# A change to a kernel

A Trainium2 kernel in Tile. Each change is traced through the code before it is run; then its result is given, and at the end why.

## The inputs

From the reference program:

~~~python
D_MODEL = 1024
BATCH = 1
SEQ = 256
DEPTH = 2
GRID_W = 64
CTX_LEN = 256
N_MIXERS = 2
NORM_EPS = 1e-6
RW_HEAD = 64
RW_HEADS = D_MODEL // RW_HEAD
DECAY_LORA = 64
AAA_LORA = 64
GATE_LORA = 128
LNX_EPS = 64e-5
DA_HEADS = 8
DA_HEAD = D_MODEL // (2 * DA_HEADS)
QBLOCK = 128
ROPE_BASE = 10000.0
ROPE_FREQS = DA_HEAD // 4
N_GROUPS = 4
EXPERTS_PER_GROUP = 8
TOP_K_IN_GROUP = 2
D_EXPERT = D_MODEL // 4
kernel_name = 'hybrid_rwkv7_diffattn_hmoe_prefix_dit'
~~~

The reference program's inputs, by name, type and shape:

~~~text
x: float32 [1, 256, 1024]
c: float32 [1, 1024]
ctx: float32 [1, 256, 1024]
c_ctx: float32 [1024]
norm1_g: float32 [2, 1024]
norm2_g: float32 [2, 1024]
w_mod: float32 [2, 1024, 6144]
b_mod: float32 [2, 6144]
rw_mu: float32 [1, 6, 1024]
rw_w_rkv: float32 [1, 3, 1024, 1024]
rw_w0: float32 [1, 2, 1024]
rw_w1: float32 [1, 2, 1024, 64]
rw_w2: float32 [1, 2, 64, 1024]
rw_a0: float32 [1, 2, 1024]
rw_a1: float32 [1, 2, 1024, 64]
rw_a2: float32 [1, 2, 64, 1024]
rw_g1: float32 [1, 1024, 128]
rw_g2: float32 [1, 128, 1024]
rw_k_k: float32 [1, 1024]
rw_k_a: float32 [1, 1024]
rw_r_k: float32 [1, 16, 64]
rw_lnx_g: float32 [1, 1024]
rw_lnx_b: float32 [1, 1024]
rw_w_o: float32 [1, 1024, 1024]
da_w_qkv: float32 [1, 1024, 3072]
da_q_norm_g: float32 [1, 64]
da_k_norm_g: float32 [1, 64]
da_lam_q1: float32 [1, 64]
da_lam_k1: float32 [1, 64]
da_lam_q2: float32 [1, 64]
da_lam_k2: float32 [1, 64]
da_subln_g: float32 [1, 128]
da_w_o: float32 [1, 1024, 1024]
moe_router_g: float32 [2, 1024, 4]
moe_router_g_b: float32 [2, 4]
moe_router_e: float32 [2, 4, 1024, 8]
moe_router_e_b: float32 [2, 4, 8]
moe_w_gate: float32 [2, 4, 8, 1024, 256]
moe_w_up: float32 [2, 4, 8, 1024, 256]
moe_w_down: float32 [2, 4, 8, 256, 1024]
~~~

## The kernel

This version passes the check below. Parts that the changes do not touch are left out, as marked.

~~~python
import math
from contextlib import ExitStack
import numpy as np
import concourse.bass as bass
import concourse.tile as tile
from concourse import mybir
F32 = mybir.dt.float32
F32R = mybir.dt.float32r
BF16 = mybir.dt.bfloat16
I32 = mybir.dt.int32
AF = mybir.ActivationFunctionType
OP = mybir.AluOpType
AX = mybir.AxisListType
PSUM = bass.MemoryType.PSUM
P = 128
D = 1024
KT = D // P
NC_ = 256
T = 512
CH = 64
NCH = T // CH
# ... lines 22 to 90 left out
def _rope():
# ... lines 92 to 99 left out
    for r in range(P):
        j = r % 64
        ax, hf, f = j // 32, (j % 32) // 16, j % 16
# ... lines 103 to 106 left out
STATIC = (2, 6)
CST = {}
SCAN_CST = ("mgk0", "mgk1", "qm", "eye", "smask")
def _consts():
# ... lines 111 to 142 left out
    for which in range(2):
        off = 0
        out = []
        for n, v in c.items():
# ... lines 147 to 151 left out
            out.append(v)
        parts.append(np.concatenate(out, 1))
    return parts
_consts()
AT_POS = dict(
    core=[16, 22, 29, 34, 34, 39],
    next=[4, 5, 11, 15, 18],
# ... lines 159 to 226 left out
c7 d7 c7 d7 c7 d7 y7 w c7 d7 c7 d7 y7 w c7 d7 c7 d7 y7 w y7*2 c7 w d7 c7*2 d7*2 y7 w c7 d7 c7 d7 y7 w c7 d7 c7 d7 y7
w c7 d7 c7 d7 c7 d7 y7 w c7 d7 c7 d7 y7 w c7 d7 c7 d7 y7 w y7*2 c7 w d7 c7 d7 y7 w c7 d7 c7 d7 y7 w c7*2 d7*2 y7*3 w
n7*3 w n7*2 w n7 w n7 w*2 n7 w*2 n7*2 w n7*2 w n7*2 w*2
"""
def scan_order():
    for w in SCAN.split():
        n, _, m = w.partition("*")
        for _ in range(int(m or 1)):
# ... lines 235 to 241 stand in the diff
        two = [([(0, 64), (1, 64)], 0), ([(6, 64), (7, 64)], 256)]
        four = [([(2 + i, 32) for i in range(4)], 128)] + [([(8 + 4 * j + i, 32) for i in range(4)], 384 + 128 * j)
                                                          for j in range(6)]
    else:
        big = [([(2 + i, 96), (30 + i, 32)], 128 + 128 * i) for i in range(2)]
        two = [([(0, 64), (1, 64)], 0)] + [([(4 + 2 * i, 64), (5 + 2 * i, 64)], 384 + 128 * i) for i in range(5)]
        four = [([(14 + 4 * j + i, 32) for i in range(4)], 1024 + 128 * j) for j in range(4)]
    kinds = dict(A=big, P=two, Q=four)
    return [kinds[c].pop(0) for c in ORDER[layer]]
def expert_loads(layer):
    return [(r, c) for es, _ in expert_units(layer) for c in range(3) for r, _ in es]
class Ring:
    def __init__(self):
        self.got, self.todo, self.pools = {}, [], []
    def third(self, dtype=F32):
        self.pools.append(self.pools.pop(0))
        pool, tag, bufs = self.pools[-1]
        return pool.tile([P, 2048], dtype, name="ring", tag=tag, bufs=bufs)
# ... lines 260 to 266 left out
class Prog:
# ... lines 268 to 275 left out
    def cst(self, n):
        i, o, w = CST[n]
        return (self.consts2 if i else self.consts)[:, o:o + w]
    def vec(self, n, p):
        return self.vecs[:, VEC[n] + p:VEC[n] + p + 1]
    def gemv_bank(self, *a, **k):
        for _ in self.gemv_steps(*a, **k):
            pass
    def gemv_steps(self, layer, b, wpool, pspool, spool, tags=(("gv_ps", 1), ("gv_pm", 1)), wb=2, cut=1,
# ... lines 285 to 295 left out
        for i, (k, u) in enumerate(steps):
            nxt = load(i + 1) if i + 1 < len(steps) else None
            for g in range(4):
                nc.tensor.matmul(ps[32 * g:32 * g + 32, u * n:(u + 1) * n], self.cst_c[:, k, :], w[:, g, :],
                                 start=(i == 0), stop=(k == 7), skip_group_check=True)
# ... lines 301 to 303 left out
        nc.scalar.copy(rows, ps)
        yield
        pm = pspool.tile([P, 4, 4, 2], F32, name="gv_pm", tag=tags[1][0], bufs=tags[1][1])
        for s in range(4):
            nc.tensor.matmul(pm[:, s].rearrange("p g r -> p (g r)"), rows[:, s * P:(s + 1) * P],
                             self.cst("sel"), start=True, stop=True)
# ... lines 310 to 379 left out
    def rwkv(self):
        tc, nc, A = self.tc, self.nc, self.A
        with ExitStack() as es:
# ... lines 383 to 400 left out
            xp = self.es.enter_context(tc.tile_pool(name="xp", bufs=1, side="right"))
# ... lines 402 to 404 left out
    def open_stream(self, pool):
        self.xp = pool
        self.X = [pool.tile([P, KT, NC_], F32, name=f"X{s}", tag=f"X{s}") for s in range(2)]
# ... lines 408 to 411 left out
    def rwkv_features(self):
# ... lines 413 to 415 left out
        with ExitStack() as es:
            fa = es.enter_context(tc.tile_pool(name="f_a", bufs=1))
            pp = es.enter_context(tc.tile_pool(name="f_ps", bufs=2, space=PSUM))
            xT = fa.tile([P, KT, T], F32, name="xT")
            nc.sync.dma_start(xT, A["xT"])
            ss = pp.tile([P, T], F32, name="ss", tag="ss", bufs=1)
# ... lines 422 to 424 left out
                nc.tensor.matmul(ss, self.cst("ones"), sq, start=(k == 0), stop=(k == 7))
# ... lines 426 to 479 left out
    def rwkv_scan_body(self):
# ... lines 481 to 483 left out
        ident = self.cst("ident")
        HS = (slice(0, 64), slice(64, 128))
        with ExitStack() as es:
            sb = es.enter_context(tc.tile_pool(name="s_sb", bufs=1))
            ps = es.enter_context(tc.tile_pool(name="s_ps", bufs=1, space=PSUM))
# ... lines 489 to 498 left out
            EP = sb.tile([P, 2, 2, NCH, CH + 1], F32, name="EP")
# ... lines 500 to 547 left out
            def feats(p, st, first=False):
# ... lines 549 to 556 left out
                at2 = sb.tile([P, 2, T], F32, name="at", tag="at", bufs=1)
# ... lines 558 to 566 left out
                def sides(z):
                    ep, em = EP[:, z, 0], EP[:, z, 1]
# ... lines 569 to 725 left out
                    t = ps.tile([P, 4, P], F32, name="tp", tag="g", bufs=3)
# ... lines 727 to 758 left out
            def solve(p, st):
# ... lines 760 to 765 left out
                X = sb.tile([P, T], F32, name="X", tag="X", bufs=1).rearrange("p (t c) -> p t c", c=16)
# ... lines 767 to 771 left out
                hf = (slice(0, 16), slice(16, 32))
# ... lines 773 to 810 left out
                tp = ps.tile([P, 16, 32], F32, name="tl", tag="sv", bufs=1)
# ... lines 812 to 829 left out
                xp = ps.tile([P, 2, NCH, 32], F32, name="xp", tag="sv", bufs=1)
# ... lines 831 to 882 left out
                py = st["py"] = ps.tile([P, T], F32, name="py", tag="py", bufs=1)
# ... lines 884 to 954 left out
                    o = ps.tile([P, T], F32, name="po", tag="mm", bufs=1)
# ... lines 956 to 990 left out
        for j, (s, _) in enumerate(segs):
# ... lines 992 to 997 left out
    def normed(self, layer, segs, TT, ss, lt, lp, pool, sc, tag, *rtag):
        nc, X, h2 = self.nc, self.X, self.h2
# ... lines 1000 to 1004 left out
            nc.tensor.transpose(lp[:, i, :], ls[:, i * P:(i + 1) * P], self.cst("ident")[0:36, 0:36])
# ... lines 1006 to 1021 left out
    def out_proj(self, zs, wname, layer, segs, gname, TT, load_res, ks=range(KT)):
        tc, nc, A, X = self.tc, self.nc, self.A, self.X
        m2 = self.modcols(layer, 2)
        with ExitStack() as es:
            es.enter_context(tc.manual_schedule(engines=ENGINES))
            wp = es.enter_context(tc.tile_pool(name="o_w", bufs=3))
            sp = es.enter_context(tc.tile_pool(name="o_s", bufs=2))
            pp = es.enter_context(tc.tile_pool(name="o_ps", bufs=2, space=PSUM))
# ... lines 1030 to 1039 left out
            ss = pp.tile([P, TT], F32, name="o_ss", bufs=1)
            lt = pp.tile([36, TT], F32, name="lt", bufs=1)
            lp = pp.tile([P, TT // P, 36], F32, name="lp", bufs=1)
            sqs = [None] * KT
            wf = None
            def sums(p):
                nc.tensor.matmul(ss, self.cst("ones"), sqs[p], start=(p == 0), stop=(p == 7))
            def logits(p):
                for j, (s, cs) in enumerate(segs):
                    nc.tensor.matmul(lt[:, cs], wf[:, j, p, :], X[s][:, p, :], start=(p + j == 0), stop=(p == 7),
                                     skip_group_check=True)
            for p in range(KT):
# ... lines 1052 to 1057 left out
                sqs[p] = sp.tile([P, TT], F32, name="o_sq", tag="sq", bufs=3)
# ... lines 1059 to 1070 left out
    def attention(self):
        tc, nc, A = self.tc, self.nc, self.A
        X = self.X
        ident = self.cst("ident")
        li = 0.8 - 0.6 * math.exp(-0.3)
        ring = self.ring
        segs = ((0, slice(0, NC_)), (1, slice(NC_, T)))
        lat = slice(NC_, T)
        with ExitStack() as es:
# ... lines 1080 to 1082 left out
            with ExitStack() as es2:
                es2.enter_context(tc.manual_schedule(engines=ENGINES))
                pp = es2.enter_context(tc.tile_pool(name="a_ps", bufs=1, space=PSUM))
                sp = es2.enter_context(tc.tile_pool(name="a_s", bufs=1))
# ... lines 1087 to 1101 left out
                    nc.tensor.matmul(lp, self.cst("ones")[0:64, :], pr, start=True, stop=True)
# ... lines 1103 to 1218 left out
                def norm_o(h, f):
                    if h < 0:
                        return
                    so = st[h]["so"]
# ... lines 1223 to 1226 left out
                def core(h):
# ... lines 1228 to 1232 left out
                    def scores(qt):
                        s = d["s"] = pp.tile([P, 2, T], F32, name="scp", tag="sc")
                        for m in range(2):
                            ms = slice(64 * m, 64 * m + 64)
# ... lines 1237 to 1252 left out
                    def flip(qt):
                        tp = pp.tile([P, 4, P], F32, name="atp", tag="atp")
                        for kt in range(4):
                            nc.tensor.transpose(tp[:, kt, :], es[qt, 0][:, kt * P:(kt + 1) * P], ident)
                        nc.scalar.copy(AT[:, qt], tp)
# ... lines 1258 to 1272 left out
                    av = pp.tile([P, 2, P], F32, name="av", tag="av")
                    ot = sp.tile([P, 2, P], F32, name="ot", tag="ot", bufs=2)
                    so = d["so"] = sp.tile([P, 2], F32, name="so", tag="so", bufs=2)
# ... lines 1276 to 1280 left out
                    for qt in range(2):
                        nc.scalar.activation(ot[:, qt, :], av[:, qt, :], AF.Copy, scale=rz[:, qt, 0:1])
                        o2 = sp.tile([P, P], F32, name="o2", tag="o2")
                        nc.scalar.activation(o2, ot[:, qt, :], AF.Square, accum_out=so[:, qt:qt + 1])
                    yield
                    for qt in range(2):
                        nc.vector.tensor_scalar(ot[:, qt, :], ot[:, qt, :], so[:, qt:qt + 1], None, op0=OP.mult)
                    yield
                    zp = pp.tile([P, 2, P], F32, name="zp", tag="av")
                    for qt in range(2):
                        nc.tensor.transpose(zp[:, qt, :], ot[:, qt, :], ident)
                    z = sp.tile([P, NC_], F32, name="z", tag="z")
                    nc.scalar.activation(z, zp.rearrange("p a t -> p (a t)"), AF.Copy, scale=sg)
                    nc.scalar.copy(ZH[:, h, :], z)
                    nc.vector.tensor_tensor(ZL[:, h, :], z, ZH[:, h, :].bitcast(F32), OP.subtract)
                    yield
                def at(*gens):
                    for i in range(40):
                        for g, pos in gens:
                            for _ in range(pos.count(i)):
                                next(g, None)
# ... lines 1302 to 1311 left out
                def out_steps():
                    for hs in (range(5), (5,), (6,), (7,)):
                        for c, h in ((c, h) for c in range(4) for h in hs):
                            if h == 0:
                                ops[c] = pp.tile([P, 2, NC_], F32, name="o_prj", tag=("prj", "prj", "sw", "ss")[c],
                                                 bufs=(2, 2, 1, 1)[c])
                            for i in range(2):
                                os = slice(i * 1024 + h * P, i * 1024 + h * P + P)
                                w = (whi[12 + c][:, os], wlo[12 + c][:, os])
                                for n, (x, y) in enumerate(((0, 0), (0, 1), (1, 0))):
                                    nc.tensor.matmul(ops[c][:, i, :], w[x], (ZH[:, h, :], ZL[:, h, :])[y],
                                                     start=(h + i + n == 0), stop=(h == 7 and n == 2),
                                                     skip_group_check=True)
                            yield
                rs = self.rs3
                sg3 = [split(c, q) for q in range(4) for c in range(3)]
                def parts(n):
                    for _ in range(n):
                        for _ in sg3.pop(0):
                            pass
                parts(3)
# ... lines 1333 to 1338 stand in the diff
                    rows_b(k)
                    if k < 6:
                        rows_a(k + 2)
                    rows_c(k)
                    if k < 6:
                        parts(1 + k % 2)
                    if k == 0:
                        smalls()
                    if k == 6:
                        lam()
                    for _, f in ways:
                        f(k)
                ZH = self.xp.tile([P, KT, NC_], F32R, name="ZH", tag="X0")
                for which in (1, 0):
                    drawn(0, which, ways[1 - which][0])
                for i in range(2):
                    nc.vector.tensor_copy(V1s[0][:, i, :], ways[2 + i][0])
                cores = [core(h) for h in range(8)]
                AP = AT_POS
                for h in range(7):
                    c = cores[h]
                    gens = [(c, AP["core"])]
                    if h > 0:
                        gens.insert(0, (cores[h - 1], AP["next"]))
                    gens.append((turned(h), AP["turned"]))
                    g = h // 2
                    if h % 2 == 0:
                        gens.append((vals(g, 2), AP["val"]))
                        if h < 6:
                            gens.append((splits([3 * g + 3]), AP["splitk"]))
                            gens.append((splits([3 * g + 4]), AP["splitv"]))
                        else:
                            gens.append((splits([1], "o"), AP["splitv"]))
                    else:
                        gens.append((vals(g + 1, 0), AP["val"]))
                        gens.append((splits([3 * g + 5]), AP["splitk"]))
                        if h == 5:
                            gens.append((splits([0], "o"), AP["splitv"]))
                    gens.append((proj(h + 1), AP["proj"]))
                    at(*gens)
                op = out_steps()
                at((cores[6], AP["next7"]), (turned(7), AP["turned7"]),
# ... lines 1381 to 1387 left out
                ss = pp.tile([P, NC_], F32, name="o_ss", tag="atp")
                rt = pp.tile([P, 2, T], F32, name="rt", tag="sc")
# ... lines 1390 to 1393 left out
                for c in range(4):
                    next(op)
                    for p in (2 * c, 2 * c + 1):
                        x = X[1][:, p, :]
# ... lines 1398 to 1401 left out
                        nc.tensor.matmul(ss, self.cst("ones"), sq, start=(p == 0), stop=(p == 7))
                        nc.tensor.matmul(lt, wf[:, 0, p, :], x, start=(p == 0), stop=(p == 7))
                ring.more(8)
                H2 = self.xp.tile([P, KT, NC_], F32, name="H2", tag="H0")
                self.h2 = lambda k: H2[:, k, :]
                self.normed(1, segs, NC_, ss, lt, rt[:, 1, 0:72].rearrange("p (i e) -> p i e", e=36), sp, sc,
                            ("sq", 2), "n4", "q_rs")
    def open_ring(self):
        tc, nc, A = self.tc, self.nc, self.A
        pool = self.es.enter_context(tc.tile_pool(name="ring", bufs=8, side="right"))
# ... lines 1412 to 1418 left out
        for j, n in enumerate(("tri", "ones")):
            nc.gpsimd.tensor_copy(self.trR[:, j], self.cst(n))
# ... lines 1421 to 1423 left out
        ring = self.ring = Ring()
        ring.pools = [(pool, "ring", 8)] * 8
# ... lines 1426 to 1428 left out
        def experts(layer, n=32):
            return [(load, (layer, r, c), A["wexp"][layer, r, :, c * 2048:(c + 1) * 2048])
                    for r, c in expert_loads(layer) if r < n]
        ring.todo = experts(0, STATIC[0]) + ["further"]
        for g in range(4):
            for i, c in enumerate((4 + g, 8 + g, g)):
                ring.todo.append((load, ("q", 3 * g + i), A["wqkv"][c]))
                if 3 * g + i == 3:
                    ring.todo.append(None)
# ... lines 1438 to 1441 left out
    def moe(self, layer, TT):
        tc, nc, A = self.tc, self.nc, self.A
        NT = TT // P
        shapes = expert_units(layer)
        C0, cap = P * len(shapes), 128
        X, h2 = self.X, self.h2
        ident = self.cst("ident")
        ring = self.ring
        third, more = ring.third, ring.more
        wrt, brt = self.wrt[:, layer], self.brt[:, layer]
        with ExitStack() as es:
            mp = es.enter_context(tc.tile_pool(name=f"m{layer}", bufs=1))
            pp = es.enter_context(tc.tile_pool(name=f"m{layer}p", bufs=1, space=PSUM))
            rp_ = es.enter_context(tc.tile_pool(name=f"m{layer}r", bufs=1))
            xp = es.enter_context(tc.tile_pool(name=f"m{layer}x", bufs=1))
            manual = tc.manual_schedule(engines=ENGINES)
            manual.__enter__()
            def st(name, *shape):
                return rp_.tile([P] + list(shape), F32, name=name)
            def bc(t, n):
                return t[:, :, None].to_broadcast([P, NT, n])
            if layer == 0:
                HI, LO = (mp.tile([P, NT, 4, 256], F32R, name=n) for n in ("HI", "LO"))
            else:
# ... lines 1466 to 1477 stand in the diff
                tp = tp.rearrange("p (a c) -> p a c", a=2)
                nc.scalar.copy(HI[:, i, o], tp)
                lows.append(lambda: nc.vector.tensor_tensor(LO[:, i, o], tp, HI[:, i, o].bitcast(F32), OP.subtract))
            def low(n):
                for _ in range(n):
                    lows.pop(0)()
# ... lines 1484 to 1490 stand in the diff
            for n, (i, hf) in enumerate(early[:7]):
                if n in (0, NT):
                    warm(rp[:, 0:4].rearrange("p a b -> p (a b)"), WARM[layer][n > 0])
                rows(i, hf)
            warm(rp[:, 0:4].rearrange("p a b -> p (a b)"), WARM[layer][2])
            lg = self.lg[:, 0:NT]
            def first_max(vals, mx, rc, n, name):
                eq = st(name + "q", NT, n)
                nc.vector.tensor_tensor(eq, vals, bc(mx, n), OP.is_ge)
                nc.vector.tensor_tensor(eq, eq, self.cst(rc)[:, None, :].to_broadcast([P, NT, n]), OP.mult)
                m = st(name + "m", NT)
                nc.vector.tensor_reduce(m, eq, AX.X, OP.max)
# ... lines 1503 to 1507 left out
            nc.vector.tensor_reduce(gm, gl, AX.X, OP.max)
            ohg = first_max(gl, gm, "r4", 4, "c")
            te = st("te", NT, 4, 8)
            nc.vector.tensor_tensor(te, lg[:, :, 4:36].rearrange("p n (g e) -> p n g e", e=8),
                                    ohg[:, :, :, None].to_broadcast([P, NT, 4, 8]), OP.mult)
            el = st("el", NT, 8)
            nc.vector.tensor_reduce(el, te.rearrange("p n g e -> p n e g"), AX.X, OP.add)
            m1 = st("m1", NT)
            nc.vector.tensor_reduce(m1, el, AX.X, OP.max)
# ... lines 1517 to 1520 left out
            nc.vector.tensor_reduce(m2, el2, AX.X, OP.max)
            oh2 = first_max(el2, m2, "r8", 8, "b")
            Ms = []
            for j, oh in enumerate((oh1, oh2)):
                m = st(f"M{j}", NT, 4, 8)
                nc.vector.tensor_tensor(m, ohg[:, :, :, None].to_broadcast([P, NT, 4, 8]),
                                        oh[:, :, None, :].to_broadcast([P, NT, 4, 8]), OP.mult)
                Ms.append(m.rearrange("p n g e -> p n (g e)"))
            M = rp_.tile([P, NT, 32], F32R, name="M")
            nc.vector.tensor_tensor(M, Ms[0], Ms[1], OP.add)
# ... lines 1531 to 1537 left out
            for i, hf in early[7:]:
                rows(i, hf)
# ... lines 1540 to 1542 left out
            rank = st("rank", NT, 32)
            nc.scalar.copy(rank, rp)
            cnt = st("cntr", 32)
            nc.scalar.copy(cnt, cn)
            def by_count():
                nonlocal rkp, base, erow, ids
                bcs = xp.tile([P, 3, 32], F32, name="bcs", tag="at", bufs=1)
                key, own, perm = (bcs[:, i] for i in range(3))
                nc.vector.scalar_tensor_tensor(key, cnt, 32.0, brt[:, 36:68], op0=OP.mult, op1=OP.add)
                cmp = xp.tile([P, 32, 32], F32, name="cmp", tag="OB", bufs=1)
                nc.vector.tensor_tensor(cmp, key[:, None, :].to_broadcast([P, 32, 32]),
                                        key[:, :, None].to_broadcast([P, 32, 32]), OP.is_gt)
                pos = st("pos", 32)
                nc.vector.tensor_reduce(pos, cmp, AX.X, OP.add)
                nc.vector.tensor_tensor(own[0:32], pos[0:32], ident[0:32, 0:32], OP.mult)
                poc = st("poc", 1)
                nc.vector.tensor_reduce(poc[0:32], own[0:32], AX.X, OP.add)
                nc.vector.tensor_scalar(perm[0:32], self.cst("iota")[0:32, 0:32], poc[0:32], None, op0=OP.is_equal)
                rt = pp.tile([32, TT], F32, name="rt", tag="y", bufs=3)
                for i in range(NT):
                    nc.tensor.transpose(rt[:, i * P:(i + 1) * P], rk[:, i, :], ident)
                rts = xp.tile([32, TT], F32, name="rts", tag="OT", bufs=2)
                nc.scalar.copy(rts, rt)
                yield
                pr = pp.tile([P, NT, 32], F32, name="pr", tag="y", bufs=3)
                ip = pp.tile([1, 32], F32, name="ip", tag="y", bufs=3)
                nc.tensor.matmul(ip, self.cst("pidx")[0:32], perm[0:32], start=True, stop=True)
                ids = rp_.tile([1, 32], I32, name="ids")
# ... lines 1571 to 1574 left out
                nc.scalar.copy(rkp, pr)
# ... lines 1576 to 1580 left out
                base = st("base", 32)
                def steps(to, *terms):
                    for (s_, f), prev in zip(terms, [None] + [to] * len(terms)):
                        if prev is None:
                            nc.vector.tensor_scalar(to, s_, f[0], f[1], op0=OP.mult, op1=OP.add)
                        else:
                            nc.vector.scalar_tensor_tensor(to, s_, f, prev, op0=OP.mult, op1=OP.add)
                at_ = (2, 4, 14, 30) if layer == 0 else (2, 6, 8)
                sst = xp.tile([P, 4, 32], F32, name="sst", tag="OT", bufs=2)
                ss_ = [sst[:, i, :] for i in range(len(at_))]
                for t, n in zip(ss_, at_):
                    nc.vector.tensor_scalar(t, pos, float(n), 32.0, op0=OP.is_ge, op1=OP.mult)
                slope = own
                if layer == 0:
# ... lines 1595 to 1597 left out
                    steps(base, (s2, (-3.0, -64.0)), (s4, 7.0), (s14, 13.0), (s30, -131.0))
                else:
# ... lines 1600 to 1602 left out
                    steps(base, (s2, (1.0, -64.0)), (s6, -5.0), (s8, 7.0))
                nc.vector.tensor_tensor(slope, slope, pos, OP.mult)
                nc.vector.tensor_tensor(base, base, slope, OP.add)
                nc.vector.tensor_tensor(cnt, cnt, shift, OP.add)
                nc.vector.tensor_tensor(rank, rank, shift[:, None, :].to_broadcast([P, NT, 32]), OP.add)
            OHs, XGs, gps = {}, {}, [None]
            def onehots(n):
                g, h = divmod(n + 1, 2)
                if h == 0 or n == 0:
                    OHs[g] = xp.tile([P, NT, 256], F32R, name="OH", tag="OH", bufs=2)
                    XGs[g] = xp.tile([P, KT, 256], F32, name="XG", tag="XG", bufs=2)
                es_ = shapes[n][0]
                of = rkp if es_[0][0] >= STATIC[layer] else rk
                parts = [es_] if es_[0][1] == es_[-1][1] else [es_[:1], es_[1:]]
                at = h * P
                for part in parts:
                    (r0, w), nj = part[0], len(part)
                    o = OHs[g][:, :, at:at + nj * w].rearrange("p n (e c) -> p n e c", c=w)
                    at += nj * w
                    for i in range(NT):
                        nc.vector.tensor_tensor(o[:, i], self.cst("iota")[:, None, 0:w].to_broadcast([P, nj, w]),
                                                of[:, i, r0:r0 + nj, None].to_broadcast([P, nj, w]), OP.is_equal)
            def gather(g, k):
                if k % 2 == 0:
                    gps[0] = pp.tile([P, 2, 256], F32, name="gp", tag="ht" if g == 0 and k % 4 else "xg", bufs=1)
                    if g + k == 0:
                        warm(gps[0][:, 0, 0:P], WARM[layer][3])
                gp = gps[0]
                c = slice(0 if g else P, 256 if 2 * g < len(shapes) else P)
                n = 0
                for i in range(NT):
                    for h in (HI, LO):
                        nc.tensor.matmul(gp[:, k % 2, c], h[:, i, k // 2, k % 2 * P:k % 2 * P + P], OHs[g][:, i, c], start=(n == 0),
                                         stop=(n == 2 * NT - 1))
                        n += 1
                if k % 2:
                    nc.scalar.copy(XGs[g][:, k - 1:k + 1, c], gp[:, :, c])
            class Unit:
                pass
            def unit(n):
                u = Unit()
                u.n, u.po = n, {}
                es_, u.base = shapes[n]
                u.ne, u.w_ = len(es_), min(w for _, w in es_)
                of = [r for r, w in es_ for _ in range(w // u.w_)]
                u.nj = len(of)
                u.PW = slice(0, P)
                u.w = lambda j, c: ring.got[layer, of[j], c]
                XG, h = XGs[(n + 1) // 2], (n + 1) % 2 * P
                u.xg = lambda k, j: XG[:, k, h + j * u.w_:h + (j + 1) * u.w_]
                return u
            def up(u, k):
                if k == 0:
                    u.pg = pp.tile([P, 512], F32, name="pg", tag="gu", bufs=1)
                for j in range(u.nj):
                    nc.tensor.matmul(u.pg[u.w_ * j:u.w_ * (j + 1), :], u.xg(k, j), u.w(j, k // 4)[:, k % 4 * 512:k % 4 * 512 + 512],
                                     start=(k == 0), stop=(k == 7))
            def act(u):
                PW = u.PW
                u.hs = xp.tile([P, 256], F32, name="hs", tag="hs", bufs=2)
                nc.scalar.activation(u.hs[PW], u.pg[PW, 0:256], AF.Silu)
                nc.vector.tensor_tensor(u.hs[PW], u.hs[PW], u.pg[PW, 256:512], OP.mult)
            def turn(u):
                PW = u.PW
                ht = pp.tile([P, 2, P], F32, name="ht", tag="ht", bufs=1)
                for f in range(2):
                    nc.tensor.transpose(ht[:, f, PW], u.hs[PW, f * P:(f + 1) * P], ident[PW, PW])
# ... lines 1670 to 1678 stand in the diff
                    for j in range(u.nj):
                        js = slice(u.w_ * j, u.w_ * (j + 1))
                        nc.tensor.matmul(u.po[n][js, :], u.HT[:, f, js], u.w(j, 2)[:, f * 1024 + n * 512:f * 1024 + n * 512 + 512], start=(f == 0),
                                         stop=(f == 1))
                PW = u.PW
                nc.scalar.activation(u.OB[PW, 0, n, :], u.po[n][PW, :], AF.Copy, scale=u.gate[PW])
                nc.vector.scalar_tensor_tensor(u.OB[PW, 1, n, :], u.po[n][PW, :], u.gate[PW],
                                               u.OB[PW, 0, n, :].bitcast(F32), op0=OP.mult, op1=OP.subtract)
            def places(u):
                sid = xp.tile([P, 1], F32, name="sid", tag="sid", bufs=2)
                nc.vector.tensor_scalar(sid, self.cst("pidx"), u.base if u.n is None else float(u.base), None, op0=OP.add)
                gs = xp.tile([P, 2], F32, name="gs", tag="gs", bufs=2)
                OT = xp.tile([P, TT], F32R, name="OT", tag="OT", bufs=2)
                for j in range(2):
                    at = xp.tile([P, TT], F32, name="at", tag="at", bufs=1)
                    nc.vector.scalar_tensor_tensor(at, SB[:, j, :], sid, WB[:, j, :], op0=OP.is_equal,
                                                   op1=OP.mult, accum_out=gs[:, j:j + 1])
                u.gate = xp.tile([P, 1], F32, name="gate", tag="gate", bufs=2)
                nc.vector.tensor_tensor(u.gate, gs[:, 0:1], gs[:, 1:2], OP.add)
                nc.vector.tensor_scalar(OT, SB[:, 0, :], sid, None, op0=OP.is_equal)
                nc.vector.scalar_tensor_tensor(OT, SB[:, 1, :], sid, OT.bitcast(F32), op0=OP.is_equal, op1=OP.add)
                u.OT = OT
            m5 = self.modcols(layer, 5)
            segs = ((0, slice(0, NC_)), (1, slice(NC_, 2 * NC_))) if TT == T else ((1, slice(0, NC_)),)
            def join(k, y):
                for s, cs in segs:
                    nc.vector.scalar_tensor_tensor(X[s][:, k, :], y[:, cs], m5[:, k, s:s + 1], X[s][:, k, :],
                                                   op0=OP.mult, op1=OP.add)
            def scatter(k, *us):
                yp = pp.tile([P, TT], F32, name="yp", tag="y", bufs=3)
                for i, (u, h) in enumerate((u, h) for u in us for h in range(2)):
# ... lines 1710 to 1715 left out
                elif n == 0:
# ... lines 1717 to 1721 left out
            def rest_of_router():
                nonlocal SB, WB, erow, nun, cb, sos
# ... lines 1724 to 1727 left out
                nc.vector.tensor_tensor(e2, m2, m1, OP.subtract)
                nc.scalar.activation(e2, e2, AF.Exp)
                gz = st("gz", NT)
                nc.vector.tensor_reduce(gz, ge, AX.X, OP.add)
                dn = st("dn", NT)
                nc.vector.tensor_scalar(dn, e2, 1.0, None, op0=OP.add)
                nc.vector.tensor_tensor(dn, dn, gz, OP.mult)
                w12 = st("w12", 2, NT)
# ... lines 1736 to 1741 stand in the diff
                nc.vector.tensor_tensor(B, cnt[:, :, None].to_broadcast([P, 32, NI]),
# ... lines 1743 to 1752 stand in the diff
                nc.vector.scalar_tensor_tensor(one, PI.rearrange("p e i -> p (e i)"), pid1,
# ... lines 1754 to 1799 stand in the diff
                u.w = lambda j, c: ws[c]
                u.ws = ws
                XG = xp.tile([P, KT, n], F32, name="XGU", tag="XG", bufs=2)
                u.xg = lambda k, j: XG[:, k, :]
                def pick():
                    oh = []
                    for j in range(2):
                        d = xp.tile([P, NT], F32, name="ud", tag="ud", bufs=2)
                        nc.vector.tensor_scalar(d, sos[j], base, None, op0=OP.subtract)
                        o = xp.tile([P, NT, n], F32, name="uo", tag="hs", bufs=2)
                        nc.vector.tensor_tensor(o, self.cst("iota")[:, None, 0:n].to_broadcast([P, NT, n]),
                                                d[:, :, None].to_broadcast([P, NT, n]), OP.is_equal)
                        oh.append(o)
                    uh = xp.tile([P, NT, n], F32R, name="uh", tag="OH", bufs=2)
                    nc.vector.tensor_tensor(uh, oh[0], oh[1], OP.add)
                    for k in range(KT):
                        gp = pp.tile([P, n], F32, name="gpu", tag="xg", bufs=1)
# ... lines 1817 to 1822 left out
                        nc.scalar.copy(XG[:, k, :], gp)
# ... lines 1824 to 1834 left out
            N = len(shapes)
            onehots(0)
            low(len(lows))
            bn = by_count()
            rr = rest_of_router()
            last = None
            for s in range(N):
                cur = unit(s) if s else None
                if s == 0:
# ... lines 1844 to 1851 stand in the diff
                        more(cur.ne)
                    if s == 0 and k == 0:
# ... lines 1854 to 1877 stand in the diff
                    side = [lambda k=k: gather(g, k) for k in range(h * 4, h * 4 + 4)] if 2 * g - 1 < N else []
                    for k in range(KT):
                        scatter(k, last)
                        if k in (0, 1, 4, 5) and side:
                            side.pop(0)()
                        if k == 3:
                            turn(cur)
# ... lines 1885 to 1888 left out
            def squares():
                sqs = []
                ss = pp.tile([P, TT], F32, name="ss3", tag="xg", bufs=1)
                for k in range(KT):
                    if k % 4 == 0:
                        sq4 = xp.tile([P, 4, TT], F32, name="sq4", tag="XG", bufs=2)
                    sqs.append(sq4[:, k % 4, :])
# ... lines 1896 to 1903 stand in the diff
            next(sqg, None)
            for k in range(KT):
                scatter(k, last)
                next(sqg, None)
                if layer == 1:
                    nc.sync.dma_start(self.out[:, k, :], X[1][:, k, :])
            manual.__exit__(None, None, None)
            nc.vector.memset(cb, float(C0))
            ecur = rp_.tile([1, P], I32, name="ecur")
            esh = rp_.tile([1, P], I32, name="esh")
# ... lines 1914 to 1919 stand in the diff
                    fetch(reg, c, u.ws, c)
                u.pick()
                for k in range(KT):
                    up(u, k)
                act(u)
                turn(u)
                places(u)
# ... lines 1927 to 1930 left out
                if layer == 1:
                    nc.sync.dma_start(self.out, X[1])
                else:
                    for _ in squares():
# ... lines 1935 to 1938 left out
def kernel(**inputs):
# ... lines 1940 to 1943 left out
    A = {n: nc.dram_tensor("in_" + n, a.shape, mybir.dt.from_np(a.dtype), kind="ExternalInput").ap()
# ... lines 1945 to 1951 left out
~~~

## The check

Each version is built for the chip and then run in the instruction-level simulator with its race detector on. The run must end, and the outputs must be finite and agree with the reference within bounds. A version can fail by a data race, a semaphore race, a deadlock, NaN or inf, wrong values, a read of memory that it has not written, or a refusal by the build. The simulator fills memory that was never written with NaN and refuses most reads of bytes that still belong to an earlier tile. Tile gives a tile its slot at its first write; tiles of one tag take their slots in the order in which the code first writes them, while other ready work may be reordered; a deadlock over slots is found when the kernel is built. The race detector takes semaphore waits and drains, with what follows from them, as order. Queue order serves between TensorE's matmuls and transposes, except in the row-tile case below; on another engine it does not order a compute instruction's write after an earlier compute instruction's read, whatever the distance. It also counts as data races, when nothing orders them, two engines on one PSUM bank and 32-partition quadrant, reads included; two matmuls from different row tiles of one tiling mode into one bank and quadrant; and two Pool instructions in which different Q7 cores both read or both write the same 16 partitions, the cores being counted from each operand's start partition. A wait on an engine's compute instruction covers its earlier compute instructions. Most reads of SBUF or PSUM bytes last written under another tensor's name are refused, padding included.

## Change 1, to the kernel above

~~~diff
--- before.py
+++ after.py
@@ -235,7 +235,7 @@
             yield n
 ORDER = ("PAPQPQPQAPQP", "PQQQQQQQP")
 AHEAD = 1
-WARM = ([4, 4, 12, 10], [4, 8, 12, 6])
+WARM = ([4, 4, 0, 8], [4, 8, 2, 3])
 def expert_units(layer):
     if layer == 1:
         big = []
@@ -1333,6 +1333,9 @@
                 self.rstd(rs, rs, D, T, 0, into=True)
                 V1s[0] = sp.tile([P, 4, 2 * P], F32, name="V1", tag="V1", bufs=2)
                 ways = [product(0, 1), product(0, 0), value(0, 0, "sw", 1), value(0, 1, "atp", 1)]
+                for _ in range(24):
+                    nc.tensor.matmul(ways[0][0][:, 0:P], self.cst("ones"), self.cst("ones"), start=True, stop=True,
+                                     skip_group_check=True)
                 rows_a(0)
                 rows_a(1)
                 for k in range(KT):
@@ -1466,12 +1469,7 @@
                 HI, LO = (self.xp.tile([P, NT, 4, 256], F32R, name=n, tag=t) for n, t in (("HI", "X0"), ("LO", "H1")))
             def rows(i, hf):
                 tag = ("gu", "y", "xg", "ht", "po", "po", "y", "gu")[hf * NT + i]
-                if tag != "po":
-                    tp = pp.tile([P, 512], F32, name="htp", tag=tag, bufs=3 if tag == "y" else 1)
-                else:
-                    if not pos_:
-                        pos_.append(pp.tile([P, 2, 512], F32, name="htp", tag="po", bufs=1))
-                    tp = pos_[0][:, (hf * NT + i) % 2, :]
+                tp = pp.tile([P, 512], F32, name="htp", tag=tag, bufs={"y": 3, "po": 2}.get(tag, 1))
                 for k in range(4):
                     nc.tensor.transpose(tp[:, k * P:(k + 1) * P], h2(hf * 4 + k)[:, i * P:(i + 1) * P], ident)
                 o = slice(hf * 2, hf * 2 + 2)
@@ -1484,7 +1482,7 @@
             def warm(ps, n):
                 for _ in range(n):
                     nc.tensor.matmul(ps, self.cst("ones"), self.cst("ones"), start=True, stop=True, skip_group_check=True)
-            lows, pos_ = [], []
+            lows = []
             trR = self.trR
             early = [(i, hf) for hf in range(2) for i in range(NT)]
             rp = pp.tile([P, 5, 32], F32, name="rp", tag="y", bufs=3)
@@ -1670,9 +1668,7 @@
                 u.HT = xp.tile([P, 2, P], F32, name="HT", tag="HT", bufs=1)
                 nc.scalar.copy(u.HT[:, :, PW], ht[:, :, PW])
             def down(u, n):
-                if n == 0:
-                    po = pp.tile([P, 2, 512], F32, name="po", tag="po", bufs=1)
-                    u.po = [po[:, i, :] for i in range(2)]
+                u.po[n] = pp.tile([P, 512], F32, name="po", tag="po", bufs=2)
                 if n == 0:
                     u.OB = xp.tile([P, 2, 2, 512], F32R, name="OB", tag="OB", bufs=1)
                 for f in range(2):
@@ -1736,6 +1732,25 @@
                 nc.vector.reciprocal(w12[:, 0, :], dn)
                 nc.vector.tensor_tensor(w12[:, 1, :], w12[:, 0, :], e2, OP.mult)
                 yield
+                own = base
+                sl = st("sl", NT, 32)
+                nc.vector.tensor_tensor(sl, rank, own[:, None, :].to_broadcast([P, NT, 32]), OP.add)
+                ov = xp.tile([P, NT, 32], F32, name="ov", tag="at", bufs=1)
+                nc.vector.tensor_scalar(ov, rank, float(cap), 65536.0, op0=OP.is_ge, op1=OP.mult)
+                nc.vector.tensor_tensor(ov, ov, sl, OP.add)
+                own_s = []
+                for j in range(2):
+                    t = st(f"ms{j}", NT, 32)
+                    nc.vector.tensor_tensor(t, Ms[j], ov, OP.mult)
+                    so = st(f"so{j}", NT)
+                    nc.vector.tensor_reduce(so, t, AX.X, OP.add)
+                    own_s.append(so)
+                yield
+                SB = rp_.tile([P, 2, TT], F32, name="SB")
+                WB = rp_.tile([P, 2, TT], F32, name="WB")
+                for to, j, of in ((SB, 0, own_s[0]), (SB, 1, own_s[1]), (WB, 0, w12[:, 0, :]), (WB, 1, w12[:, 1, :])):
+                    spread(to, j, of)
+                    yield
                 NI = 8 if layer == 0 else 4
                 B = xp.tile([P, 32, NI], F32, name="B", tag="hs", bufs=2)
                 thr = self.cst("thr")[:, cap // 64 - 1:cap // 64 - 1 + NI]
@@ -1743,10 +1758,12 @@
                                         thr[:, None, :].to_broadcast([P, 32, NI]), OP.is_gt)
                 one = xp.tile([P, 32 * NI], F32, name="one", tag="hs", bufs=2)
                 nc.vector.memset(one, 1.0)
+                yield
                 PI = st("PI", 32, NI)
                 nc.vector.tensor_tensor_scan(PI.rearrange("p e i -> p (e i)"), one, B.rearrange("p e i -> p (e i)"), 0.0,
                                              OP.mult, OP.add)
                 nc.vector.tensor_tensor(B, B, self.cst("iota")[:, 0:32][:, :, None].to_broadcast([P, 32, NI]), OP.mult)
+                yield
                 pid1 = st("pid1", 1)
                 nc.vector.tensor_scalar(pid1, self.cst("pidx"), 1.0, None, op0=OP.add)
                 EUc = st("EUc", 1)
@@ -1754,46 +1771,43 @@
                                                B.rearrange("p e i -> p (e i)"), op0=OP.is_equal, op1=OP.mult)
                 nc.vector.tensor_reduce(EUc, one, AX.X, OP.add)
                 yield
-                ep = pp.tile([1, P], F32, name="ep", tag="y", bufs=3)
-                nc.tensor.matmul(ep, EUc, ident, start=True, stop=True)
-                own = base
                 DO = st("DO", 32, NI)
                 nc.vector.tensor_tensor(DO[:, :, 1:], PI[:, :, 1:], PI[:, :, 0:NI - 1], OP.subtract)
                 nc.vector.tensor_scalar(DO[:, :, 1:], DO[:, :, 1:], 64.0, -64.0, op0=OP.mult, op1=OP.add)
                 nc.vector.tensor_scalar(DO[:, :, 0], PI[:, :, 0], 64.0, float(C0 - cap - 64), op0=OP.mult, op1=OP.add)
                 nc.vector.tensor_tensor(DO[:, :, 0], DO[:, :, 0], own, OP.subtract)
-                sl = st("sl", NT, 32)
-                nc.vector.tensor_tensor(sl, rank, own[:, None, :].to_broadcast([P, NT, 32]), OP.add)
+                yield
                 ov = xp.tile([P, NT, 32], F32, name="ov", tag="at", bufs=1)
                 for i in range(1, NI + 1):
                     nc.vector.scalar_tensor_tensor(ov, rank, float(cap + 64 * (i - 1)),
                                                    DO[:, None, :, i - 1].to_broadcast([P, NT, 32]), op0=OP.is_ge, op1=OP.mult)
                     nc.vector.tensor_tensor(sl, sl, ov, OP.add)
+                    if i % 2 == 0:
+                        yield
                 sos = []
-                t = ov
                 for j in range(2):
-                    nc.vector.tensor_tensor(t, Ms[j], sl, OP.mult)
-                    so = st(f"so{j}", NT)
-                    nc.vector.tensor_reduce(so, t, AX.X, OP.add)
+                    nc.vector.tensor_tensor(ov, Ms[j], sl, OP.mult)
+                    so = st(f"sf{j}", NT)
+                    nc.vector.tensor_reduce(so, ov, AX.X, OP.add)
                     sos.append(so)
                 yield
+                ep = pp.tile([1, P], F32, name="ep", tag="y", bufs=3)
+                nc.tensor.matmul(ep, EUc, ident, start=True, stop=True)
                 erow = rp_.tile([1, P], I32, name="erow")
                 nc.vector.tensor_copy(erow, ep)
                 nun = rp_.tile([1, 1], I32, name="nun")
                 nc.vector.tensor_copy(nun, PI[0:1, 31, NI - 1:NI])
                 cb = st("cb", 1)
-                SB = rp_.tile([P, 2, TT], F32, name="SB")
-                WB = rp_.tile([P, 2, TT], F32, name="WB")
-                for to, j, of in ((SB, 0, sos[0]), (SB, 1, sos[1]), (WB, 0, w12[:, 0, :]), (WB, 1, w12[:, 1, :])):
-                    bp = pp.tile([P, TT], F32, name="bp", tag="y", bufs=3)
-                    for i in range(NT):
-                        nc.tensor.transpose(bp[:, i * P:(i + 1) * P], of[:, i:i + 1].to_broadcast([P, P]), ident)
-                    nc.scalar.copy(to[:, j, :], bp)
-                    yield
+                yield
+            def spread(to, j, of):
+                bp = pp.tile([P, TT], F32, name="bp", tag="y", bufs=3)
+                for i in range(NT):
+                    nc.tensor.transpose(bp[:, i * P:(i + 1) * P], of[:, i:i + 1].to_broadcast([P, P]), ident)
+                nc.scalar.copy(to[:, j, :], bp)
             SB = WB = sos = erow = nun = cb = rkp = base = ids = None
             def beyond(base):
                 u = Unit()
-                u.nj, u.n, u.base, u.w_ = 1, None, base, 64
+                u.nj, u.n, u.base, u.w_, u.po = 1, None, base, 64, {}
                 n = 64
                 u.PW = slice(0, n)
                 ws = {}
@@ -1844,8 +1858,9 @@
                     next(bn, None)
                     for k in range(KT):
                         gather(0, k)
+                        if k == (5 if layer == 0 else 6):
+                            next(bn, None)
                     cur = unit(0)
-                    next(bn, None)
                 for k in range(KT):
                     up(cur, k)
                     if k % 4 == 3:
@@ -1854,24 +1869,25 @@
                         next(bn, None)
                         onehots(1)
                         onehots(2)
-                    elif s == 0 and k in (2, 3, 5):
+                    elif s == 0 and k in (2, 3):
                         next(rr)
+                    elif s > 1 and k in (3, 6):
+                        next(rr, None)
                     elif s and k == 1:
                         places(cur)
-                    elif s % 2 and k == 4:
+                    if s % 2 and k == 4:
                         for n in (s + 2, s + 3):
                             if n < N:
                                 onehots(n)
                 act(cur)
                 if s == 0:
-                    side = [lambda k=k: gather(1, k) for k in range(KT)]
-                    for k, f in enumerate(side):
-                        f()
-                        if k in (1, 2, 3, 4):
+                    for k in range(KT):
+                        if k < 4:
                             next(rr)
-                        if k == 4:
+                        if k == 3:
                             places(cur)
-                        if k == 2:
+                        gather(1, k)
+                        if k == 3:
                             turn(cur)
                 else:
                     g, h = divmod(s + 3, 2)
@@ -1896,8 +1912,10 @@
                     yield
                     for s, cs in segs:
                         nc.scalar.activation(sqs[k][:, cs], X[s][:, k, :], AF.Square)
-                    for i in [k - 3] * (k > 2) + [5, 6, 7] * (k == 7):
-                        nc.tensor.matmul(ss, self.cst("ones"), sqs[i], start=(i == 0), stop=(i == 7))
+                    if k > 0:
+                        nc.gpsimd.tensor_tensor(sqs[0], sqs[0], sqs[k], OP.add)
+                warm(ss[:, 0:P], 6)
+                nc.tensor.matmul(ss, self.cst("ones"), sqs[0], start=True, stop=True)
                 nc.scalar.copy(self.rs3, ss)
                 yield
             sqg = squares() if layer == 0 else iter(())
@@ -1914,6 +1932,8 @@
             nc.vector.tensor_copy(ecur, erow)
             nv = nc.values_load(nun[0:1, 0:1], min_val=0, max_val=24)
             with tc.For_i(0, nv, 1):
+                for j in range(2):
+                    spread(SB, j, sos[j])
                 u = beyond(cb)
                 reg = nc.sync.value_load(ecur[0:1, 0:1], min_val=0, max_val=31)
                 for c in range(3):
~~~

### Trace

1. The hunks, in order.
 - `WARM` becomes `([4, 4, 0, 8], [4, 8, 2, 3])`: counts of dummy matmuls.
 - Attention: 24 matmuls into `ways[0][0][:, 0:P]` before `rows_a(0)`.
 - `rows`: the `po` tag goes from one [P,2,512] tile to [P,512] tiles with bufs 2; `pos_` goes.
 - `down`: `u.po[n]` is its own tile, tag `po`, bufs 2.
 - `rest_of_router`: overflow-masked slots `own_s` and `SB`/`WB` come first; `B`, `one` (tag `hs`, bufs 2), `PI`, `DO`, `ov` (tag `at`, bufs 1), `sos`, `ep` come later, with more yields between them. `spread` becomes a function; `beyond` gets `u.po = {}`.
 - Main loop: `next(bn)` moves into the gather loop; `next(rr)` at s == 0 for k 2, 3, then k 0..3 of the gather(1) loop; `next(rr, None)` for s > 1 at k 3 and 6; the onehots branch becomes its own `if`.
 - `squares`: GpSimd sums the squares, then 6 warm matmuls and one real matmul.
 - Overflow loop: `spread(SB, j, sos[j])` for both j.

2. PSUM space. The tags are gu 1, y 3, xg 1, ht 1 and po 2 banks of 2 KiB. Before, po was one 4 KiB tile, now two of 2 KiB. The sum stays 8 banks.

3. Does `rows` lose a tile that a deferred `lows` lambda still reads? In layer 0, indices 4 and 5 each take one of the two po slots, as the two halves did before. `low(len(lows))` runs before the first `down`. In layer 1 NT is 2, so only gu, y, xg and ht occur. This closes.

4. `down`: is `u.po` a container in every path? `unit` sets `u.n, u.po = n, {}`, and `beyond` now sets it too. The evacuations on ScalarE and VectorE read `u.po[n]` inside the same `down`, so a later unit's tile waits for its release.

5. The 24 dummy matmuls: fp32 operands of 128 columns, output P columns of a PSUM tile, TensorE only. The body of `product` is left out. The Trainium skill's PSUM page says that a `first_mm` matmul clears the bits of the bank and overwrites, so a later accumulation whose first matmul carries that flag discards them. What product issues after that cannot be read here.

6. `squares`: `nc.gpsimd.tensor_tensor(sqs[0], sqs[0], sqs[k], OP.add)` has three SBUF fp32 operands from partition 0, legal for GpSimd. Two `sq4` tiles fill tag `XG`, bufs 2: sqs[0..3] and sqs[4..7]; both are live to the end and no third appears within. Each Q7 core keeps its own 16 partitions. The sum over 8 tiles then meets `ones` in one matmul, the same total. The dummies write `ss[:, 0:P]` before the real matmul with start=True overwrites. Nothing fails there.

7. Are `SB` and `WB` written before `places` reads them? Yields of `rr`: #1 after `w12`, #2 after `own_s`, #3 to #6 after the four spreads. Old calls numbered 3 + 4 = 7 and old yields to the last spread numbered 7, so the left-out head has no yield. New calls at s = 0: k = 2 gives #1, k = 3 gives #2, then gather loop k = 0, 1, 2, 3 give #3, #4, #5, #6. `places(cur)` at k == 3 comes after its `next`. All four rows are written.

8. Continue the count. #7 is after `nc.vector.memset(one, 1.0)`, #8 after the scan and the product into `B`, #9 after `EUc`, #10 after `DO`. In layer 0, NI = 8 gives #11 to #14 in the `ov` loop, #15 after `sos`, #16 at the end. Calls: s = 1 makes none; s = 2 makes #7 (k = 3) and #8 (k = 6); s = 3 makes #9 and #10; s = 4 makes #11 and #12; s = 5 makes #13 and #14. In layer 0, twenty calls for s = 2..11 exhaust the generator; in layer 1, fourteen calls against eight remaining yields do too.

9. Tag `hs`, bufs 2: does anything else take a slot while `B` and `one` are live? `act` takes `u.hs = xp.tile(... tag="hs", bufs=2)` once per unit. First-write order is hs(0), hs(1), B, one, hs(2). hs(0) and hs(1) are done after `turn(0)` and `turn(1)`, both before s = 2, so B and one take both slots at s = 2, k = 3. Then `act(cur)` of s = 2 writes hs(2) and needs a slot. The last accesses of `B` and `one` are `scalar_tensor_tensor(one, PI..., pid1, B...)` and `tensor_reduce(EUc, one, ...)`, which the code issues at #9, s = 3, k = 3.

10. Can #9 run before hs(2)? The block sits inside `manual = tc.manual_schedule(engines=ENGINES)`, entered before and exited only after the last `scatter(k, last)`. The hand-placed generators presume that the engines follow code order. In that order VectorE has `tensor_tensor(u.hs, u.hs, u.pg)` of s = 2 ahead of the #9 instructions. It waits for the Silu on ScalarE, which waits for a slot, which waits for the VectorE `scalar_tensor_tensor` behind it. That is a closed cycle. The old code held B and one across one yield only, within unit 0's up loop (k = 3 to k = 5), before `act(cur)`.

11. Same question for tag `at`, bufs 1. The second `ov` is first written after #10, at s = 4, k = 3, and is used until #15. `places(cur)` at s = 5, k = 1 writes `at`, between #12 and #13. `ov` at i = 5..8 and the `sos` products follow it on VectorE. The at tile waits for ov's release, behind it on the same queue: a second cycle, independent of the first. In layer 1 the `hs` cycle stands again with the same numbers.

12. Remaining places. `next(bn, None)` at k == 5 or 6 of the gather loop precedes the later one at up k = 0, the same number of calls, and `rkp` is still made before `onehots(1)`. The overflow loop's `spread` writes `SB` from `sos` before `places` reads it. New `st` tiles ms0, ms1 are 512 B each per partition in layer 0, small.

13. Ranking. The arithmetic, the PSUM split and the squares hold by the steps above. The slot cycle on `hs` comes first, at unit 2 of layer 0, with the `at` cycle behind it. It depends on code order holding under `manual_schedule`; the definition of ENGINES is left out, yet a scheduler free to hoist #9 would be the only escape. The forecast is a deadlock over slots, found at the build.

Verdict before the run: it deadlocks (chance of passing: 14 in 100).

### Result

The version deadlocked.

~~~text
DeadlockException: Deadlock detected!
Tile hs_8228 (needed by I-8229, InstActivation from kernel.py::1661) is waiting for a slot of tag 'hs' (without tag= or offset=, a tile's tag is its name) of pool 'm0x' (bufs=2); all of that tag's slots are held by B_8209, one_8211.
Tile yp_8261 (needed by I-8262, InstMatmult from kernel.py::1707) is waiting for a slot of tag 'y' of pool 'm0p' (bufs=3); all of that tag's slots are held by yp_8231, yp_8244, yp_8257.
Tile ring_8319 (needed by I-8320, InstDMACopy from kernel.py::1847) is waiting for a slot of tag 'ring' (without tag= or offset=, a tile's tag is its name) of pool 'ring' (bufs=8); all of that tag's slots are held by ring_8041, ring_8043, ring_8153, ring_8164, ring_8196, ring_8207, ring_8224, ring_8226.
If the tiles on a line above must be live at the same time, raise bufs= for their tag or give some of them another tag.
  line 1967, in kernel: with tile.TileContext(nc) as tc:
~~~

## Trying a fix

Steps 9 and 10 found it: `B_8209` and `one_8211` hold both `hs` slots needed by `hs_8228`; step 11 found the sibling on `at`. The yields inside those lifetimes are the fault. Removing them closes both cycles without extra SBUF, unlike new tags.

~~~diff
--- before.py
+++ after.py
@@ -1759,10 +1759,8 @@
                 one = xp.tile([P, 32 * NI], F32, name="one", tag="hs", bufs=2)
                 nc.vector.memset(one, 1.0)
-                yield
                 PI = st("PI", 32, NI)
                 nc.vector.tensor_tensor_scan(PI.rearrange("p e i -> p (e i)"), one, B.rearrange("p e i -> p (e i)"), 0.0,
                                              OP.mult, OP.add)
                 nc.vector.tensor_tensor(B, B, self.cst("iota")[:, 0:32][:, :, None].to_broadcast([P, 32, NI]), OP.mult)
-                yield
                 pid1 = st("pid1", 1)
                 nc.vector.tensor_scalar(pid1, self.cst("pidx"), 1.0, None, op0=OP.add)
@@ -1783,6 +1781,4 @@
                                                    DO[:, None, :, i - 1].to_broadcast([P, NT, 32]), op0=OP.is_ge, op1=OP.mult)
                     nc.vector.tensor_tensor(sl, sl, ov, OP.add)
-                    if i % 2 == 0:
-                        yield
                 sos = []
                 for j in range(2):
~~~

`B` and `one` now live wholly at s = 2, k = 3, before `act`; the second `ov` lives at s = 3, k = 3, after `places`. The remaining yields are #7 to #10, exhausted during s = 3 in both layers. `ep` moves earlier but follows `EUc`, and its `y` slot depends only on the release of earlier `yp` tiles. Space for `ms0` and `ms1`, and the left-out body of `product`, remain the main risks; a pass is likely. Chance of passing: 81 in 100.

The patched version passed the check.

The pass confirms that no tile wait is left unsatisfiable and that the outputs agree with the reference within bounds; it does not test the removal for `hs` or for `at` alone, and the patched version was not run on a chip. It cures the fault. It gives up the split of the `B`, `one` and `ov` work over several resumes, while the earlier `SB` and `WB` and the other yields stay. Raising `bufs` for both tags would keep the split if SBUF has room, but that was not run.

## Why change 1 failed

Tiles of one tag are first written in code order. Under a manual schedule that fixes the engines' order, a tile that lives across a `yield` therefore deadlocks when the main loop, before the resume with its last use, asks for the slot it holds and queues work that waits for that slot on the engine of the last use. Before the change, one resume in unit 0 held the whole life of `B` and `one`, and a later one that of the only `ov` there was, each with no `act` or `places` between.

On a chip. The build stops while the instructions are being ordered, so no program exists and nothing reaches a chip.

The trace in hindsight. The forecast of the trace was right. Steps 8 to 10 decided it: the yield count, the slot order in `hs`, and the cycle through `act(cur)`.

Step 10 is false in "held B and one across one yield only, within unit 0's up loop (k = 3 to k = 5)". They crossed no yield: a single resume at k = 3 ran from the write of `B` to the reduce into `EUc`.

Step 11's second cycle, on `at`, is not in the message and was not run alone. The patched version no longer has it, since the second `ov` now crosses no yield.

Step 10 leaned on ENGINES, which is left out; the deadlock shows that the last uses were not hoisted. Step 5 left `product` open, and step 7 inferred that the unseen generator head has no yield; the pass met no fault from either.

To carry over. When a change splits a generator with new yields under a manual schedule, count its resumes against the main loop, and check that no tile in a shared tag stays live across a later request for its slot when work that needs the new tile is queued ahead of the old tile's last use.
